# A change to a kernel

A Trainium2 kernel in Tile. Each change is traced through the code before it is run; then its result is given, and at the end why.

## The inputs

From the reference program:

~~~python
D_MODEL = 1024
BATCH = 1
SEQ = 256
DEPTH = 2
N_MIXERS = 3
GDN_DK = 128
GDN_DV = 128
GDN_HEADS = D_MODEL // GDN_DK
GDN_CONV = 4
GDN_CHUNK = 64
GDN_QK = GDN_HEADS * GDN_DK
GDN_V = GDN_HEADS * GDN_DV
GDN_IN = 2 * GDN_QK + 2 * GDN_V + 2 * GDN_HEADS
MOBA_DH = 128
MOBA_HEADS = D_MODEL // MOBA_DH
MOBA_BLOCK = 256
MOBA_TOPK = 3
MOBA_QBLOCK = 16
ROPE_THETA = 500000.0
ROPE_DIMS = MOBA_DH // 4
RET_DK = 256
RET_DV = 512
RET_HEADS = D_MODEL // RET_DK
RET_CHUNK = 128
XPOS_BASE = 10000.0
D_FF = ((8 * D_MODEL + 3 * 256 - 1) // (3 * 256)) * 256
DEEPNORM_ALPHA = (2 * DEPTH) ** 0.25
DEEPNORM_BETA = (8 * DEPTH) ** -0.25
LN_EPS = 1e-5
NORM_EPS = 1e-6
NEG_INF = -1e30
F32 = jnp.float32
kernel_name = 'hybrid_gdn_moba_retention_deepnorm'
_drawn_inputs = setup_inputs
def setup_inputs(seed: int = 0) -> dict:
    key = jax.random.key(seed)
    ks = jax.random.split(key, 24)
    n_a = len(range(0, DEPTH, N_MIXERS))
    n_b = len(range(1, DEPTH, N_MIXERS))
    n_c = len(range(2, DEPTH, N_MIXERS))
    def dense(k, shape, fan_in, gain=1.0):
        return jax.random.normal(k, shape, F32) * (gain * fan_in ** -0.5)
    def gain(k, shape):
        return 1.0 + 0.02 * jax.random.normal(k, shape, F32)
    x = jax.random.normal(ks[0], (BATCH, SEQ, D_MODEL), F32)
    a_w_in = dense(ks[1], (n_a, D_MODEL, GDN_IN), D_MODEL)
    a_conv = dense(ks[2], (n_a, GDN_CONV, 2 * GDN_QK + GDN_V), GDN_CONV)
    a_a_log = jnp.log(jax.random.uniform(ks[3], (n_a, GDN_HEADS), F32, 1.0, 16.0))
    dt = jnp.exp(jax.random.uniform(ks[4], (n_a, GDN_HEADS), F32, math.log(1e-3), math.log(1e-1)))
    a_dt_bias = dt + jnp.log(-jnp.expm1(-dt))
    a_norm_g = gain(ks[5], (n_a, GDN_DV))
    a_w_out = dense(ks[6], (n_a, GDN_V, D_MODEL), GDN_V, DEEPNORM_BETA)
    b_w_qkv = dense(ks[7], (n_b, D_MODEL, 3 * MOBA_HEADS * MOBA_DH), D_MODEL)
    b_w_out = dense(ks[8], (n_b, MOBA_HEADS * MOBA_DH, D_MODEL), MOBA_HEADS * MOBA_DH, DEEPNORM_BETA)
    c_w_in = dense(ks[9], (n_c, D_MODEL, 2 * RET_HEADS * RET_DK + 2 * RET_HEADS * RET_DV), D_MODEL)
    c_gn_g = gain(ks[10], (n_c, RET_HEADS * RET_DV))
    c_w_out = dense(ks[11], (n_c, RET_HEADS * RET_DV, D_MODEL), RET_HEADS * RET_DV, DEEPNORM_BETA)
    f_w13 = dense(ks[12], (DEPTH, D_MODEL, 2 * D_FF), D_MODEL)
    f_w2 = dense(ks[13], (DEPTH, D_FF, D_MODEL), D_FF, DEEPNORM_BETA)
    ln1_g = gain(ks[14], (DEPTH, D_MODEL))
    ln1_b = 0.02 * jax.random.normal(ks[15], (DEPTH, D_MODEL), F32)
    ln2_g = gain(ks[16], (DEPTH, D_MODEL))
    ln2_b = 0.02 * jax.random.normal(ks[17], (DEPTH, D_MODEL), F32)
    return {'x': x, 'a_w_in': a_w_in, 'a_conv': a_conv, 'a_a_log': a_a_log, 'a_dt_bias': a_dt_bias,
            'a_norm_g': a_norm_g, 'a_w_out': a_w_out, 'b_w_qkv': b_w_qkv, 'b_w_out': b_w_out,
            'c_w_in': c_w_in, 'c_gn_g': c_gn_g, 'c_w_out': c_w_out, 'f_w13': f_w13, 'f_w2': f_w2,
            'ln1_g': ln1_g, 'ln1_b': ln1_b, 'ln2_g': ln2_g, 'ln2_b': ln2_b}
def setup_inputs(seed=0):
    import zlib
    import numpy as np
    out = dict(_drawn_inputs(seed))
    spreads = {}
    factors = {'a_norm_g': 21.988}
    for name, (base, spread) in spreads.items():
        noise = np.random.default_rng([zlib.crc32(name.encode()), seed]).standard_normal(out[name].shape)
        drawn = base * np.exp(spread * noise) if base else spread * noise
        out[name] = jnp.asarray(drawn.astype(out[name].dtype))
    for name, factor in factors.items():
        out[name] = (out[name] * factor).astype(out[name].dtype)
    return out
~~~

## The kernel

This version passes the check below. Parts that the changes do not touch are left out, as marked.

~~~python
import heapq
import math
from collections import deque
from contextlib import ExitStack
import numpy as np
import concourse.bass as bass
import concourse.tile as tile
from concourse import mybir
from concourse._compat import with_exitstack
F32 = mybir.dt.float32
F32R = mybir.dt.float32r
AF = mybir.ActivationFunctionType
OP = mybir.AluOpType
AX = mybir.AxisListType
P = 128
D = 1024
SEQ = 256
NT = SEQ // P
KT = D // P
H = 8
HC = 2 * H
DFF = 2816
NFF = DFF // P
ALPHA = 4.0 ** 0.25
SCALE = 128.0 ** -0.5
NEG = -1e30
UCOLS = 1024
NB8 = 9
NT2 = 6
NRAW = 3
NHL = 9
NUNIT = 204
NWARM = 10
NSMALL = 40
LAT = 0.13
SLACK_PE = 0.0
DELTA = 0.1
EPS = 0.0
GET_PRIO = (3.5, 3.3), (4.5, 0), (12.5, 5.9), (17.0, 3.6), (18.0, 11.7)
LOAD_PRIO = 6.35
LOAD_LAG = 0.0
PR = dict(gates=2.5, decay=5.2, blocks=0, doubling=1, core=2.5, out0=3.2, z=1, k=2.6, q=4.0, v=1.4, late=3.0, ln=0, ffn=5.6, att=4.4)
POLL = "poll"
ORDER = "k0 k1 k2 k3 q0 q1 q2 q3 z0 v0 v1 v2 v3 z1"
PARTS = (0, 512), (512, 768), (768, 1024)
class Job:
    def __init__(self, gen=None, prio=0.0, t0=0.0):
        self.gen, self.prio, self.t0 = gen, prio, t0
        self.ops, self.end = deque(), {}
    def ready(self, eng, dep=True):
        t = self.t0
        for e, (cross, same) in self.end.items():
            if e == eng:
                t = max(t, same)
            elif dep:
                t = max(t, cross)
        return t
    def last(self):
        return max([self.t0] + [c for c, _ in self.end.values()])
class Clock:
    def __init__(self):
        self.t = dict(pe=0.0, act=0.0, dve=0.0, pool=0.0, sp=0.0, dma=0.0)
        self.main = self.cur = Job()
        self.main_pe = 0.0
        self.table = None
    def issue(self, j, eng, cost, fn, after=0.0, small=False, dep=True, xfer=None, lat=2.2):
        t = self.t
        cost = cost() if callable(cost) else cost
# ... lines 69 to 82 left out
    def now(self):
        return self.t["pe"]
class Slots:
    def __init__(self, tag, n):
        self.tag, self.free = tag, [(0.0, i) for i in range(n)]
        heapq.heapify(self.free)
def width(ap):
    return math.prod(ap.shape[1:])
def _first_use():
    tokens, features, both = 2.73, 2.88, 2.78
    ffn = [(8, tokens)] + ([(1, both)] * 4 + [(1, tokens)] * 2) * 7 + [(1, both)] * 8 + [(8, tokens)]
    f, t = [], 0.0
    for n, step in ([(4, tokens) if s[0] == "z" else (1, features) for s in ORDER.split() for _ in range(1 + (s[0] != "z"))]
                    + [(8, tokens)] + ffn + [(8, tokens)] + [(1, both)] * 16 + [(8, tokens)] + ffn):
        f += [t + step / 2 * k for k in range(n)]
        t += step * n
    return f
@with_exitstack
def trunk_kernel(ctx: ExitStack, tc: tile.TileContext, xT, xtok, wst, wgate, conv, alog, dtb,
                 normg, lnp, rope, out):
    nc = tc.nc
    cst = ctx.enter_context(tc.tile_pool(name="cst", bufs=1))
    wp = ctx.enter_context(tc.tile_pool(name="wp", bufs=1))
    big = ctx.enter_context(tc.tile_pool(name="big", bufs=1))
    wk = ctx.enter_context(tc.tile_pool(name="wk", bufs=2))
    psum = ctx.enter_context(tc.tile_pool(name="psum", bufs=1, space=bass.MemoryType.PSUM))
    dram = ctx.enter_context(tc.tile_pool(name="dram", bufs=1, space=bass.MemoryType.DRAM))
    ctx.enter_context(tc.manual_schedule())
    ck = Clock()
    T = ck.t
    done = {}
    def op(eng, cost, fn, after=0.0, **kw):
        if ck.cur.gen is None:
            return ck.issue(ck.cur, eng, cost, fn, after, **kw)
        ck.cur.ops.append((eng, cost, fn, kw))
    def then(fn):
        if ck.cur.gen is None:
            fn()
        else:
            ck.cur.ops.append((None, 0.0, fn, {}))
    def act(out_, in_, func=AF.Copy, after=0.0, **kw):
        base = 0.09 + 0.00083 * width(out_)
        base += 0.06 * any(not isinstance(kw.get(a, 1.0), float) for a in ("scale", "bias"))
        base += 0.095 * ("accum_out" in kw)
        def cost():
            if func in (AF.Exp, AF.Silu) and func != ck.table:
                ck.table = func
                return base + 1.3
            return base
        return op("act", cost, lambda: nc.scalar.activation(out_, in_, func, **kw), after)
    def dve(out_, cost, fn, after=0.0, **kw):
        return op("dve", cost, fn, after, small=width(out_) <= 300, **kw)
    def tt(out_, a, b, alu, after=0.0, rate=1.0):
        return dve(out_, 0.06 + 0.00105 * rate * width(out_), lambda: nc.vector.tensor_tensor(out_, a, b, op=alu), after)
    def stt(out_, a, s, b, op0, op1, **kw):
        dve(out_, 0.12 + 0.00105 * width(out_),
            lambda: nc.vector.scalar_tensor_tensor(out_, a, s, b, op0=op0, op1=op1), **kw)
    def ts(out_, a, s0, s1, op0, op1=None):
        kw = {} if op1 is None else dict(op1=op1)
        dve(out_, 0.08 + 0.0008 * width(out_), lambda: nc.vector.tensor_scalar(out_, a, s0, s1, op0=op0, **kw))
    def vcopy(out_, a):
        dve(out_, 0.06 + 0.0008 * width(out_), lambda: nc.vector.tensor_copy(out_, a))
    def recip(out_, a):
        dve(out_, 0.06 + 0.0065 * width(out_), lambda: nc.vector.reciprocal(out_, a))
    def vsum(out_, a):
        dve(out_, 0.06 + 0.00105 * width(a), lambda: nc.vector.tensor_reduce(out_, a, axis=AX.X, op=OP.add))
    def ptt(out_, a, b, alu):
        cost = max(1.0, 0.17 * width(out_) + 0.55) if alu == OP.pow else 0.15 + 0.0025 * width(out_)
        op("pool", cost, lambda: nc.gpsimd.tensor_tensor(out_, a, b, op=alu))
    def pts(out_, a, s0, s1, op0, op1=None):
        kw = {} if op1 is None else dict(op1=op1)
        op("pool", 0.15 + 0.0025 * width(out_), lambda: nc.gpsimd.tensor_scalar(out_, a, s0, s1, op0=op0, **kw))
    def pstt(out_, a, s, b, op0, op1):
        op("pool", 0.15 + 0.0025 * width(out_),
           lambda: nc.gpsimd.scalar_tensor_tensor(out_, a, s, b, op0=op0, op1=op1))
    def pmemset(out_, v):
        op("pool", 0.05 + 0.00085 * width(out_), lambda: nc.gpsimd.memset(out_, v))
    def select(out_, a, pattern, cmp, fill, mult):
        op("pool", 0.12 + 0.0015 * width(out_),
           lambda: nc.gpsimd.affine_select(out_, a, pattern=pattern, compare_op=cmp, fill=fill, base=0,
                                           channel_multiplier=mult))
    def mm(out_, lhs, rhs, start=True, stop=True, **kw):
        n = width(out_)
        if lhs.dtype == F32R:
            cost = 0.0126 + 0.000419 * n
        elif lhs.shape[0] < P:
            cost = 0.002 * n
        elif lhs.shape[1] <= 32:
            cost = 0.0005 * n
        else:
            cost = 0.008 + 0.00167 * max(n, 128)
        op("pe", cost, lambda: nc.tensor.matmul(out_, lhs, rhs, start=start, stop=stop, **kw))
    def transpose(out_, src):
        op("pe", 0.11, lambda: nc.tensor.transpose(out_, src, ident[:src.shape[0], :src.shape[0]]))
    def transposes(ps, parts):
        for j, src in enumerate(parts):
            transpose(ps[:, j], src)
    def dma(queue, dst, src, xfer=0.1):
        pool = queue is nc.gpsimd
        op("pool" if pool else "sp", 1.05 if pool else 0.1, lambda: queue.dma_start(dst, src), xfer=xfer)
    def split(hi, lo, src, after=0.0):
        tt(lo, src, hi.bitcast(F32), OP.subtract, act(hi, src, after=after))
    class Stream:
        def __init__(self):
            self.raw, self.hi, self.lo = {}, {}, {}
            self.loaded = self.piece = self.freed = 0
            self.late, self.first_at = [], {}
            self.arrive, self.ready, self.job = {}, {}, Job()
            self.pend = deque()
            self.first_use = _first_use()
            self.freet = {u - NHL: 0.0 for u in range(NHL)}
            self.pieces = [(u, a, b) for u in range(NUNIT)
                           for a, b in (((0, UCOLS // 2), (UCOLS // 2, UCOLS)) if u < NSMALL else ((0, UCOLS),))]
            self.pieces[1:3] = self.pieces[2:0:-1]
        def load(self):
            i = self.loaded
            self.loaded += 1
            self.raw[i] = wp.tile([P, 2 * UCOLS], F32, tag="raw", name=f"raw{i}", bufs=NRAW)
            t = self.pend.popleft() if self.pend else 0.0
            self.arrive[2 * i] = self.arrive[2 * i + 1] = ck.issue(
                self.job, "sp", 0.1, lambda: nc.sync.dma_start(self.raw[i], wst[i]), t, xfer=2.92, lat=1.1)
        def first(self, s, arrive):
            i, n = (0, 4) if s < 4 else (1, 2)
            if i >= self.loaded:
                self.loaded = i + 1
                self.raw[i] = wp.tile([P, 2 * UCOLS], F32, tag="raw", name=f"raw{i}", bufs=NRAW)
            c = slice(s % 4 * 2 * UCOLS // n, (s % 4 + 1) * 2 * UCOLS // n)
            nc.sync.dma_start(self.raw[i][:, c], wst[i, :, c])
            T["dma"] = arrive - 1.1
            self.first_at[s] = arrive
            if i:
                self.arrive[s - 2] = self.first_at[s]
        def lead(self, u):
            return self.first_use[u] - ck.main_pe
        def start(self):
            if self.piece >= len(self.pieces) or len(self.late) > 1:
                return 1e9
            u, a, b = self.pieces[self.piece]
            if u >= self.freed + NHL:
                return 1e9
            if u // 2 >= self.loaded:
                return 1e9
            return max(self.arrive[u] if u > 1 else self.first_at[2 * u + a * 2 // UCOLS], self.freet[u - NHL])
        def start_rest(self):
            return self.late[0][0] if self.late else 1e9
        def prio(self, u):
            lead = self.lead(u)
            return next((p for t, p in GET_PRIO if lead < t), 8.0)
        def head(self):
            u, a, b = self.pieces[self.piece]
            if a == 0:
                self.hi[u] = wp.tile([P, UCOLS], F32R, tag="hi", name=f"hi{u}", bufs=NHL)
                self.lo[u] = wp.tile([P, UCOLS], F32R, tag="lo", name=f"lo{u}", bufs=NHL)
            raw = self.raw[u // 2][:, u % 2 * UCOLS:(u % 2 + 1) * UCOLS]
            cur, ck.cur = ck.cur, self.job
            t = act(self.hi[u][:, a:b], raw[:, a:b], after=self.start())
            ck.cur = cur
            self.late.append((t, u, a, b, raw[:, a:b]))
            self.piece += 1
        def rest(self):
            t, u, a, b, raw = self.late.pop(0)
            cur, ck.cur = ck.cur, self.job
            t = tt(self.lo[u][:, a:b], raw, self.hi[u][:, a:b].bitcast(F32), OP.subtract, t)
            ck.cur = cur
            if b == UCOLS:
                self.ready[u] = t
                if u % 2 and 2 * (self.loaded + len(self.pend)) < NUNIT:
                    self.pend.append(t + LOAD_LAG)
        def get(self, u):
            while u not in self.ready:
                assert u < self.freed + NHL, (u, self.freed)
                if self.late:
                    self.rest()
                elif u // 2 >= self.loaded:
                    self.load()
                else:
                    self.head()
            ck.main.t0 = max(ck.main.t0, self.ready[u])
            return self.hi[u], self.lo[u]
        def free(self, n=1):
            for _ in range(n):
                del self.hi[self.freed], self.lo[self.freed]
                self.freet[self.freed] = ck.now + LAT
                self.freed += 1
    ws = Stream()
    jobs = []
    def spawn(gen, prio=3.0):
        then(lambda cur=ck.cur: jobs.append(Job(gen, prio, max(cur.last(), ck.now if cur is ck.main else 0.0))))
    def advance(j, polled):
# ... lines 272 to 285 left out
                def barrier(r=r):
                    j.t0 = j.last() + (r or 0.0)
                    j.end = {}
# ... lines 289 to 301 left out
    def tick():
        polled = set()
        while True:
            for j in list(jobs):
                if j not in polled and (not j.ops or j.ops[0][0] is None):
                    advance(j, polled)
            best = None
            for eng in ("pe", "act", "dve", "pool", "sp"):
                if eng != "pe" and T[eng] > ck.now + DELTA:
                    continue
                lim = ck.now + SLACK_PE if eng == "pe" else max(T[eng], ck.now) + EPS
                cand = [(j.prio, j.ready(eng, j.ops[0][3].get("dep", True)), n, j) for n, j in enumerate(jobs)
                        if j.ops and j.ops[0][0] == eng]
                if eng == "act":
                    if ws.piece < len(ws.pieces):
                        cand.append((ws.prio(ws.pieces[ws.piece][0]), ws.start(), -1, ws.head))
                elif eng == "dve" and ws.late:
                    cand.append((ws.prio(ws.late[0][1]), ws.start_rest(), -1, ws.rest))
                elif eng == "sp" and ws.pend:
                    cand.append((LOAD_PRIO, ws.pend[0], -1, ws.load))
                cand = [c for c in cand if c[1] <= lim]
                if cand:
                    best = min(cand, key=lambda c: c[:3])[3]
                    break
            if best is None:
                return
            if isinstance(best, Job):
                eng, cost, fn, kw = best.ops.popleft()
                ck.issue(best, eng, cost, fn, **kw)
            else:
                best()
    def mark(*names):
        def fn(j=ck.cur):
            for n in names:
                done[n] = j.last()
        then(fn)
    def wait(*names):
        while not all(n in done for n in names):
            yield POLL
        ck.cur.t0 = max([ck.cur.t0] + [done[n] for n in names])
    def idle(ready, what):
        n = 0
        while not ready():
            T["pe"] += 0.1
            tick()
            n += 1
            assert n < 2000, (what, ck.now, [(j.gen, j.ops) for j in jobs])
    def until(*names):
        idle(lambda: all(n in done and done[n] <= ck.now + 0.05 for n in names), names)
        ck.main.t0 = max([ck.main.t0] + [done[n] for n in names])
    slots = {"A": Slots("A", 4), "P": Slots("P", 4), "t2": Slots("t2", NT2), "at": Slots("at", 4)}
    owner = {}
    def take(tag, name):
        t, i = heapq.heappop(slots[tag].free)
        owner[name] = tag, i
        ck.cur.t0 = max(ck.cur.t0, t)
        return f"{tag}_{i}"
    def has(tag, keep=0):
        f = slots[tag].free
        return len(f) > keep and f[0][0] <= ck.now + 0.2
    def rel(*names):
        def fn(j=ck.cur):
            for name in names:
                tag, i = owner.pop(name)
                heapq.heappush(slots[tag].free, (j.last(), i))
        then(fn)
    def bank(tag, name):
        while not has(tag):
            yield POLL
        return psum.tile([P, 512], F32, tag=take(tag, name), name=name, bufs=1)
    def quad(tag, name):
        return (yield from bank(tag, name)).rearrange("p (a b) -> p a b", a=4)
    def main_bank(tag, name):
        idle(lambda: has(tag), name)
        return psum.tile([P, 512], F32, tag=take(tag, name), name=name, bufs=1)
    def t2(name, shape=(P, 512), keep=0):
        while not has("t2", keep):
            yield POLL
        return wk.tile(list(shape), F32, tag=take("t2", name), name=name, bufs=1)
    def b8(name, shape, dtype=F32):
        return big.tile(shape, dtype, tag="b8", name=name, bufs=NB8)
    ui = [0]
    def proj_w(ps):
        hi, lo = (c.rearrange("p (k c) -> p k c", c=P) for c in ws.get(ui[0]))
        for k in range(KT):
            for n, (a, b) in enumerate(((hi, xTh), (hi, xTl), (lo, xTh))):
                mm(ps, a[:, k], b[:, k], start=(k == n == 0), stop=(k == KT - 1 and n == 2))
            tick()
        ws.free()
        ui[0] += 1
    def proj_2(ps):
        hi, lo = (c.rearrange("p (k c) -> p k c", c=P) for c in ws.get(ui[0]))
        both, one = ps.rearrange("p a b -> p (a b)"), ps[:, 0]
        for k in range(KT):
            mm(both, hi[:, k], xT2[:, k].rearrange("p a b -> p (a b)"), start=(k == 0), stop=False)
            tick()
        for k in range(KT):
            mm(one, lo[:, k], xTh[:, k], start=False, stop=(k == KT - 1))
            tick()
        ws.free()
        ui[0] += 1
    def half_bank(name):
        return main_bank("P", name).rearrange("p (a b) -> p a b", a=2)
    def half_sum(s, ps, pname):
        act(s, ps[:, 1])
        yield
        tt(s, s, ps[:, 0], OP.add)
        rel(pname)
        yield
    def proj_x(ps, u, t):
        tk = slice(t * P, (t + 1) * P)
        n = 0
        for j in range(4):
            hi, lo = (c.rearrange("p (k c) -> p k c", c=512) for c in ws.get(u + j))
            for k in range(2):
                for a, b in ((xTh, hi), (xTl, hi), (xTh, lo)):
                    mm(ps, a[:, 2 * j + k, tk], b[:, k], start=(n == 0), stop=(n == 3 * KT - 1))
                    n += 1
                    tick()
            if t == 1:
                ws.free()
    def acc_out(acc, ot, unit, t, first, last, cols=None):
        tk = slice(t * P, (t + 1) * P)
        hi, lo = unit
        oh, ol = ot
        for n, a, b in cols or ((0, 0, 512), (1, 0, 512)):
            c = slice(n * 512 + a, n * 512 + b)
            for i, (x, w) in enumerate(((oh, hi), (ol, hi), (oh, lo))):
                mm(acc[t][n][:, a:b], x[:, tk], w[:, c], start=first and i == 0, stop=last and i == 2)
                tick()
    lnt = {}
    halves = [slice(0, 512), slice(512, 1024)]
    def ln_tiles(t, row):
        if row not in lnt:
            lnt[row] = load_gb(row), b8(f"y{row}", [P, 2, D])
        return lnt[row][0], lnt[row][1][:, t]
    def residual(t, hres, row, c):
        return lnt[row if hres is None else hres][1][:, t, c]
    def layer_norm(t, acc, names, hres, row, last=False):
        gb, y = ln_tiles(t, row)
        mv = wk.tile([P, 24], F32, tag="lnmv", name=f"lnmv{row}{t}", bufs=2)
        st = wk.tile([P, 4], F32, tag="lnst", name=f"lnst{row}{t}", bufs=2)
# ... lines 444 to 476 left out
    def ln_finish(t, row, n, y):
# ... lines 478 to 488 left out
        if n:
            yield from wait(("xn", row, t, 0), ("xn", row, t, 1))
            mark(("x", row, t))
    def finish_acc(acc, names, t, row, slabs, hres, last=False):
        spawn(layer_norm(t, acc, names, hres, row, last), PR["ln"])
        parts = PARTS if last and t == 1 else ((0, 512), (512, 1024))
        for n, (c0, c1) in enumerate(parts):
            cols = ((c0 // 512, c0 % 512, c0 % 512 + c1 - c0),)
            a = acc
            if last and t == 1:
                ps = main_bank("P", f"pl{n}")
                a = {t: [ps, ps]}
            for i, (ot, unit) in enumerate(slabs):
                acc_out(a, ot, unit, t, a is not acc and i == 0, i == len(slabs) - 1, cols)
            done["acc", row, t, n] = a[t][c0 // 512], ck.now + LAT
    def load_gb(row):
        gb = b8(f"gb{row}", [P, 2, D])
        dma(nc.sync, gb.rearrange("p a b -> p (a b)"),
            bass.AP(tensor=lnp.tensor, offset=lnp.offset + 2 * row * D, ap=[[0, P], [1, 2 * D]]), 2.92)
        return gb
    def new_acc(name, t):
        names = [f"{name}{t}{n}" for n in range(2)]
        return [main_bank("A", n) for n in names], names
    ones = cst.tile([P, P], F32, name="ones")
    nc.gpsimd.memset(ones, 1.0)
    pw = psum.tile([P, 512], F32, tag="A_3", name="pwarm", bufs=1)
    def warm(n):
        for _ in range(n):
            nc.tensor.matmul(pw[:, :P], ones, ones, start=True, stop=True)
    warm(NWARM)
    xraw = b8("xraw", [P, KT, SEQ])
    wg = cst.tile([P, KT, 32], F32, name="wg")
    xt = [4.1, 4.1, 5.1, 5.1, 6.5, 6.5, 7.5, 7.5]
    al = cst.tile([P, 2, H], F32, name="al")
    ea = cst.tile([P, H], F32, name="ea")
# ... lines 524 to 534 left out
    cw = cst.tile([P, 24, 4], F32, name="cw")
    nc.sync.dma_start(cw, conv)
    ws.load()
    ng = cst.tile([P, 1], F32, name="ng")
    nc.sync.dma_start(ng, normg)
    rp = cst.tile([64, 2, SEQ], F32, name="rp")
    nc.sync.dma_start(rp, rope)
    T.update(act=4.1, pe=0.0)
    ident = cst.tile([P, P], F32, name="ident")
    nc.gpsimd.affine_select(ident, ones, pattern=[[-1, P]], compare_op=OP.is_equal, fill=0.0, base=0,
                            channel_multiplier=1)
    sum4 = cst.tile([P, 16], F32, name="sum4")
# ... lines 547 to 550 left out
    upper = cst.tile([P, P], F32, name="upper")
    nc.gpsimd.affine_select(upper, ones, pattern=[[1, P]], compare_op=OP.is_ge, fill=0.0, base=0,
                            channel_multiplier=-1)
    phalf = cst.tile([P, HC], F32, name="phalf")
    nc.gpsimd.memset(phalf, 0.5)
    nhalf = cst.tile([P, HC], F32, name="nhalf")
    nc.gpsimd.memset(nhalf, -0.5)
    T["pool"] = 5.0
    cmask = cst.tile([P, 2 * P], F32, name="cmask")
    xT2 = big.tile([P, KT, 2, SEQ], F32R, tag="xT2", name="xT2", bufs=1)
    xTh, xTl = xT2[:, :, 0], xT2[:, :, 1]
    beta = cst.tile([P, H, 2], F32, name="beta")
    e2 = cst.tile([P, H, 2], F32, name="e2")
    e2f = e2.rearrange("p h c -> p (h c)")
    eg = cst.tile([P, H], F32, name="eg")
    bB = cst.tile([P, 16], F32, name="bB")
    big_t = {}
# ... lines 568 to 571 left out
    gT = cst.tile([P, 16, 16], F32, name="gT")
    tB = misc[:, 12:16].rearrange("p a b -> p (a b)")
    def gates(pg):
# ... lines 575 to 582 left out
        ba = cst.tile([P, 2, H, 2], F32, name="ba")
        vcopy(ba, pg2[:, :32].rearrange("p (c s h) -> p s h c", c=2, s=2))
        rel("pgate2")
        gt = cst.tile([P, 6, H, 2], F32, name="gt")
        xa, at, s2, acc = gt[:, 1], gt[:, 2], gt[:, 3], gt[:, 4]
# ... lines 588 to 590 left out
        act(at, at, AF.Exp, scale=-1.0)
        act(gt[:, 0], ba[:, 0], AF.Exp, scale=-1.0)
        act(ea, al[:, 0], AF.Exp)
        nea = cst.tile([P, H], F32, name="nea")
# ... lines 595 to 612 left out
        gg = cst.tile([P, H, 2], F32, name="gg")
# ... lines 614 to 622 left out
        gT = cst.tile([16, P], F32, name="gT")
        vcopy(gT, pc[0:16, 128:256])
        d1 = dram.tile([16, P], F32, name="d1")
        d2 = dram.tile([HC, P], F32, name="d2")
        grow = big_t["grow"] = b8("grow", [P, HC, P])
        dT = big_t["dT"] = b8("dT", [P, HC, P])
        dma(nc.sync, d1, gT)
        bT = cst.tile([16, P], F32, name="bT")
        vcopy(bT, pc[0:16, 256:384])
        ngc = cst.tile([P, 16], F32, name="ngc")
        ts(ngc, pc[:, 0:16], -1.0, None, OP.mult)
        tt(e2f, pc[:, 16:32], ngc, OP.add)
        rel("pcum")
        for j in range(4):
            spawn(decay(j, d1, ngc), PR["decay"])
        act(e2, e2, AF.Exp)
        act(eg, ngc.rearrange("p (h c) -> p h c", c=2)[:, :, 1], AF.Exp, scale=-1.0)
        mark("e2")
        yield from wait(*[("decay", j) for j in range(4)])
        g1 = grow.rearrange("p (h c) t -> p h c t", c=2)[:, :, 1]
        act(g1, g1, AF.Exp)
        mark("decay")
        yield
        dma(nc.gpsimd, d2, bT)
        yield
# ... lines 648 to 654 left out
        pmemset(xBT.rearrange("p a b -> p (a b)")[:, 0:256:17], 1.0)
        mark("gates")
        pmemset(cmask, 0.0)
        select(cmask[:, P:], cmask[:, P:], [[-1, P]], OP.is_ge, NEG, 1)
    def decay(j, d1, ngc):
        grow, dT = big_t["grow"], big_t["dT"]
        c = slice(4 * j, 4 * j + 4)
        dma(nc.sync, grow[:, c].rearrange("p a b -> p (a b)"),
            bass.AP(tensor=d1.tensor, offset=d1.offset + 512 * j, ap=[[0, P], [1, 512]]), 0.95)
        yield
        select(dT[:, c], grow[:, c], [[0, 4], [1, P]], OP.is_ge, NEG, -1)
        for i in range(c.start, c.stop):
            act(dT[:, i], dT[:, i], AF.Exp, bias=ngc[:, i:i + 1])
        mark(("decay", j))
    def conv_silu(dst, ps, pname, ft0, name):
        y = yield from t2(f"cy{name}", (P, 2, SEQ))
        for f in range(2):
            act(y[:, f], ps[:, f], AF.Copy, scale=cw[:, ft0 + f, 3:4])
        yield
        for s in (1, 2, 3):
            for f in range(2):
                w = cw[:, ft0 + f]
                stt(y[:, f, s:], ps[:, f, :SEQ - s], w[:, 3 - s:4 - s], y[:, f, s:], OP.mult, OP.add)
            if s == 3:
                rel(pname)
            yield
        then(lambda j=ck.cur: setattr(j, "prio", j.prio + PR["late"]))
        yield from wait("decay")
        act(dst, y, AF.Silu)
        rel(f"cy{name}")
        yield
    def to_tokens(src, name):
        ps = yield from quad("A", name)
        transposes(ps, [src[:, i // 2, (i % 2) * P:(i % 2 + 1) * P] for i in range(4)])
        return ps
    def sumsq(ps, ss, j, name):
        for i in range(4):
            sq = wk.tile([P, P], F32, tag="sq", name=f"sq{name}{i}")
            act(sq, ps[:, i], AF.Square, accum_out=ss[:, 4 * j + i:4 * j + i + 1])
    kT = b8("kT", [P, H, SEQ])
    ssk = cst.tile([P, HC], F32, name="ssk")
    ssq = cst.tile([P, HC], F32, name="ssq")
    nk = cst.tile([P, HC], F32, name="nk")
    eq = cst.tile([P, HC], F32, name="eq")
    l21 = cst.tile([P, 16, 16], F32, name="l21")
    dG, dX, dXT = (dram.tile([HC, 4, 32, 32], F32, name=n) for n in ("dG", "dX", "dXT"))
    def place(d, r, c, w=16):
        return bass.AP(tensor=d.tensor, offset=d.offset + 32 * r + c, ap=[[1024, 64], [32, 16], [1, w]])
    def keys(j, ps, pname):
# ... lines 704 to 708 left out
        for i in range(4):
            kc = kT[:, 2 * j + i // 2, (i % 2) * P:(i % 2 + 1) * P]
            mm(pg[:, i], kc, kc)
        yield
        gdT = big_t["gdT"]
        tt(gdT[:, 4 * j:4 * j + 4], pg, big_t["dT"][:, 4 * j:4 * j + 4], OP.mult)
        rel(f"gram{j}")
        mark(("gd", j))
        if j == 3:
            spawn(blocks(), PR["blocks"])
        pt = yield from to_tokens(kT[:, 2 * j:2 * j + 2], f"ptk{j}")
        yield
# ... lines 721 to 725 left out
        if j == 3:
            yield from wait(*[("ssk", i) for i in range(4)])
            ts(nk, ssk, 1e-6, None, OP.add)
            yield
            ptt(nk, nk, phalf, OP.pow)
            mark("nk")
    def load_l21():
        yield from wait("gates")
        for h in range(2):
            dma(nc.sync, l21[64 * h:64 * h + 64], place(dG, 0, 16), 0.4)
        mark("l21")
        yield
    def out_diag(out32):
        out32(nc.sync, dX, (0, 16), (0, 16), xB)
        out32(nc.sync, dXT, (0, 16), (0, 16), xBT)
        mark("diag")
        yield
    def blocks():
        gdT = big_t["gdT"]
        yield from wait("gates", *[("gd", j) for j in range(4)])
        for b in range(4):
            r = slice(32 * b, 32 * b + 32)
# ... lines 748 to 756 left out
        cB = cst.tile([P, 2, 16], F32, name="cB")
# ... lines 758 to 764 left out
        def sub(t, r, c, n, ap):
            a = t[:, r, c:c + 1]
            return bass.AP(tensor=a.tensor, offset=a.offset, ap=[list(a.ap[0])] + ap)
# ... lines 768 to 780 left out
        def out32(q, d, r, c, src):
            for h in range(2):
                t = src[64 * h:64 * h + 64]
                dma(q, bass.AP(tensor=d.tensor, offset=d.offset + 32 * r[h] + c[h],
                               ap=[[1024, 64], [32, t.shape[1]], [1, t.shape[2]]]), t, 0.65)
# ... lines 786 to 796 left out
        yield
        yield from wait("l21")
        act(gT, l21.rearrange("p a b -> p b a"))
        yield
# ... lines 801 to 814 left out
        yield
        yield from wait("diag")
        Xc = big_t["Xc"] = tB.rearrange("p (a b) -> p a b", a=16)
        Vc = big_t["Vc"] = w.rearrange("p (a b) -> p a b", a=16)
# ... lines 819 to 826 left out
    def diagonal(Xc, Vc):
        X, V = big_t["X"], big_t["V"]
        for b in (0, 32):
            act(X[b:b + 32, :, b:b + 32], Xc[b:b + 32])
        for b in (64, 96, 0, 32):
            act(V[b:b + 32, :, b:b + 32], Vc[b:b + 32])
        yield from wait(("lv32", 0), ("lv32", 1))
        rel("wa")
        mark("diagonal")
    def doubling(G):
        gdT, X, V, Xc, Vc = (big_t[n] for n in ("gdT", "X", "V", "Xc", "Vc"))
        c = slice(8 * G, 8 * G + 8)
        py = (yield from bank("A", f"py{G}"))[:, :256].rearrange("p (a b) -> p a b", a=8)
# ... lines 840 to 861 left out
        yield
        yield from wait("diagonal")
        py = (yield from bank("A", f"py64{G}")).rearrange("p (a b) -> p a b", a=8)
        for i in range(8):
# ... lines 866 to 881 left out
    def mm4(tag, name, lhs, rhs):
        ps = yield from quad(tag, name)
        for i in range(4):
            mm(ps[:, i], lhs[:, i], rhs[:, i])
        return ps
    def queries(j, ps, pname):
        if j == 0:
            big_t["qT"] = b8("qT", [P, H, SEQ])
            big_t["aT"] = big_t["dT"]
        qT, aT = big_t["qT"], big_t["aT"]
        yield from conv_silu(qT[:, 2 * j:2 * j + 2], ps, pname, 2 * j, f"q{j}")
        pt = yield from to_tokens(qT[:, 2 * j:2 * j + 2], f"ptq{j}")
        yield
        sumsq(pt, ssq, j, f"q{j}")
        rel(f"ptq{j}")
        yield from wait(("gd", j))
        pa = yield from quad("A", f"pa{j}")
        for i in range(4):
            c = slice((i % 2) * P, (i % 2 + 1) * P)
            mm(pa[:, i], kT[:, 2 * j + i // 2, c], qT[:, 2 * j + i // 2, c])
        yield
        tt(aT[:, 4 * j:4 * j + 4], pa, big_t["dT"][:, 4 * j:4 * j + 4], OP.mult)
        rel(f"pa{j}")
        g1 = big_t["grow"].rearrange("p (h c) t -> p h c t", c=2)[:, 2 * j:2 * j + 2, 1]
# ... lines 906 to 908 left out
        if j == 3:
            yield from wait("nk", *[("q", i) for i in range(4)])
            ts(eq, ssq, 1e-6, 128.0 * 1e-6, OP.add, OP.mult)
            mark("q")
    def values(j, ps, pname):
        vt = yield from t2(f"vt{j}", (P, 2, SEQ))
        yield from conv_silu(vt, ps, pname, 16 + 2 * j, f"v{j}")
        yield from wait("nk", "q")
        pt = yield from to_tokens(vt, f"ptv{j}")
        rel(f"vt{j}")
        yield
        if "nv" not in big_t:
            big_t["nv"] = b8("nv", [P, HC, P])
        for i in range(4):
            act(big_t["nv"][:, 4 * j + i], pt[:, i], scale=nk[:, 4 * j + i:4 * j + i + 1])
        rel(f"ptv{j}")
        mark(("nv", j))
    ms = cst.tile([P, 3, 2, H], F32, name="ms")
    eqv = eq.rearrange("p (h c) -> p c h", c=2)
    oT = {}
    def core(G):
        hs = slice(4 * G, 4 * G + 4)
        yield from wait(("nv", 2 * G), ("nv", 2 * G + 1), ("V", 2 * G), ("V", 2 * G + 1))
        Vv, Av, nvv = (t.rearrange("p (h c) t -> p c h t", c=2) for t in (big_t["V"], big_t["aT"], big_t["nv"]))
        k1, q1 = kT[:, hs, P:], big_t["qT"][:, hs, P:]
        zz = big_t["zz"]
        def sb(name, pname, ps, **kw):
            yield
            t = yield from t2(f"{name}{G}", (P, 4, P))
            act(t, ps, **kw)
            rel(pname)
            return t
        def fin(c, pname, ps):
            for i in range(4):
                sq = wk.tile([P, P], F32, tag="sq", name=f"so{G}{c}{i}")
                act(sq, ps[:, i], AF.Square, accum_out=ms[:, 0, c, 4 * G + i:4 * G + i + 1])
            yield
            stt(ms[:, 1, c, hs], ms[:, 0, c, hs], 1.0 / 128, eqv[:, c, hs], OP.mult, OP.add)
            yield
            ptt(ms[:, 2, c, hs], ms[:, 1, c, hs], nhalf[:, :4], OP.pow)
            yield
            yield from wait(("z", G, c))
            for i in range(4):
                h = 4 * G + i
                z = zz[:, c, h * P:(h + 1) * P]
                stt(z, ps[:, i], ms[:, 2, c, h:h + 1], z, OP.mult, OP.mult)
            rel(pname)
            spawn(gate_out(G, c), PR["core"])
        def out0(u0):
            po0 = yield from mm4("A", f"po0{G}", Av[:, 0, hs], u0)
            rel(f"u0{G}")
            yield from fin(0, f"po0{G}", po0)
# ... lines 961 to 982 left out
        for i in range(4):
            mm(po[:, i], q1[:, i], s1[:, i], start=True, stop=False)
            mm(po[:, i], Av[:, 1, 4 * G + i], u1[:, i], start=False, stop=True)
        rel(f"s1{G}", f"u1{G}")
        mark(("core", G))
        yield
        yield from fin(1, f"po1{G}", po)
    def gates_z(G, t, pz):
        if "zz" not in big_t:
            big_t["zz"] = b8("zz", [P, 2, D])
        yield from wait("decay")
        act(big_t["zz"][:, t, 512 * G:512 * G + 512], pz, AF.Silu)
        rel(f"pz{G}{t}")
        mark(("z", G, t))
    def gate_out(G, t):
        yield from wait(*[("V", j) for j in range(4)])
        if "oTh" not in oT:
            oT["oTh"] = b8("oTh", [P, KT, SEQ], F32R)
            oT["oTl"] = b8("oTl", [P, KT, SEQ], F32R)
        zz = big_t["zz"]
# ... lines 1003 to 1013 left out
    def load_res():
        yield from wait(("core", 0), ("core", 1))
        y = b8("y0", [P, 2, D])
        dma(nc.sync, y, xtok, 2.92)
        lnt[0] = load_gb(0), y
        yield
        mark("res")
    pg = main_bank("A", "pgate")
    first_ps = main_bank("P", "pckeys0").rearrange("p (a b) -> p a b", a=2)
    def first_step(u, n):
        hi, lo = (c[u].rearrange("p (k c) -> p k c", c=P) for c in (ws.hi, ws.lo))
        for i, (a, b) in enumerate(((hi, xTh), (hi, xTl), (lo, xTh))):
            for k in (2 * n, 2 * n + 1):
                mm(first_ps[:, u], a[:, k], b[:, k], start=u == k == i == 0, stop=k == KT - 1 and i == 2,
                   skip_group_check=True)
    first_ready = []
    for n in range(4):
        c = slice(2 * n, 2 * n + 2)
        order = [lambda: split(xTh[:, c], xTl[:, c], xraw[:, c], xt[2 * n])]
        for w in [(), (0, 1)][n % 2 == 0]:
            order.append(lambda: (ws.head(), ws.rest()))
        if n == 2:
            order[:2] = order[1::-1]
        for fn in order:
            fn()
        for u in range(2):
            if n == 3 and u == 0:
                for k in range(KT):
                    c = 32 * (k % 4)
                    mm(pg[c:c + 32, :SEQ], wg[:, k], xraw[:, k], start=(k < 4), stop=(k >= 4))
                spawn(gates(pg), PR["gates"])
            first_step(u, n)
    ck.main.t0 = T["dve"] + LAT
    for u in range(2):
        ws.get(u)
        ws.free()
    ui[0] = 2
    for part in ORDER.split():
        which, j = dict(k=keys, q=queries, v=values, z=None)[part[0]], int(part[1])
        if which is None:
# ... lines 1054 to 1067 left out
    spawn(load_res())
    def out_proj_norm(ot, hres, row, order, name):
        acc, names, seen, slabs = {}, {}, [0] * KT, []
        for t, k in order:
# ... lines 1072 to 1089 left out
        ui[0] += KT
    def ffn(li, hres, row, last=False):
        hts = {}
        def ht(f):
            if f // 4 not in hts:
                hts[f // 4] = b8(f"ht{li}_{f}", [P, 2, 4, SEQ], F32R)
            t = hts[f // 4]
            return t[:, 0, f % 4], t[:, 1, f % 4]
# ... lines 1098 to 1139 left out
        def ff(f):
            ps = []
            for j in range(2):
                ps.append(half_bank(f"pf{li}{f}{j}"))
                proj_2(ps[j])
            spawn(act_mul(f, ps), PR["ffn"])
# ... lines 1146 to 1176 left out
    def keep_v(t, G, pv):
        act(vv[:, t, 512 * G:512 * G + 512], pv)
        rel(f"pv{t}{G}")
        mark(("vv", t, G))
        yield
# ... lines 1182 to 1190 left out
    def attention(h, ps):
        while not has("at"):
            yield POLL
        w = big.tile([P, 4, 512], F32, tag="b8", name=f"at{h}", bufs=NB8)
# ... lines 1195 to 1212 left out
        mx = wk.tile([P, 8], F32, tag="mx", name=f"mx{h}", bufs=4)
# ... lines 1214 to 1252 left out
    ffn(1, 2, 3, last=True)
    idle(lambda: not jobs, "end")
def _units(w):
    k, n = w.shape[0] // P, w.shape[1] // P
    return list(w.reshape(k, P, n, P).transpose(2, 1, 0, 3).reshape(n, P, k * P))
def _units_x(w):
    return list(w.reshape(4, 2, P, 512).transpose(0, 2, 1, 3).reshape(4, P, 2 * 512))
def _weights(i):
# ... lines 1261 to 1266 left out
    u += list(i["a_w_out"][0].reshape(KT, P, D))
    def ffn(l):
        w13, w2 = i["f_w13"][l], i["f_w2"][l].reshape(NFF, P, D)
        g, v = _units(w13[:, :DFF]), _units(w13[:, DFF:])
        c = _units_x(w13[:, :512]) + _units_x(w13[:, DFF:DFF + 512])
        for p in range(9):
            c += [g[4 + 2 * p], v[4 + 2 * p], g[5 + 2 * p], v[5 + 2 * p]]
            if p < 7:
                c += [w2[2 * p], w2[2 * p + 1]]
        return c + list(w2[14:])
# ... lines 1277 to 1279 left out
    order = np.r_[0:16, 32:48, 16:32, 48:P]
# ... lines 1281 to 1285 left out
def _rope():
    half = 16
    inv = np.power(np.float32(500000.0), -np.arange(half, dtype=np.float32) / np.float32(half)).astype(np.float32)
    ang = np.arange(SEQ, dtype=np.float32)[None, :] * inv[:, None]
    c, s = np.cos(ang).astype(np.float32), np.sin(ang).astype(np.float32)
    one, zero = np.ones_like(c), np.zeros_like(c)
    return np.ascontiguousarray(np.stack([np.concatenate([c, one, c, one]), np.concatenate([-s, zero, s, zero])], 1))
def kernel(**inputs):
# ... lines 1294 to 1312 left out
    args = [nc.dram_tensor(k, v.shape, F32, kind="ExternalInput").ap() for k, v in arrays.items()]
    out = nc.dram_tensor("out_0_dram", (SEQ, D), F32, kind="ExternalOutput").ap()
# ... lines 1315 to 1319 left out
~~~

## The check

Each version is built for the chip and then run in the instruction-level simulator with its race detector on. The run must end, and the outputs must be finite and agree with the reference within bounds. A version can fail by a data race, a semaphore race, a deadlock, NaN or inf, wrong values, a read of memory that it has not written, or a refusal by the build. The simulator fills memory that was never written with NaN and refuses most reads of bytes that still belong to an earlier tile. Tile gives a tile its slot at its first write; tiles of one tag take their slots in the order in which the code first writes them, while other ready work may be reordered; a deadlock over slots is found when the kernel is built. The race detector takes semaphore waits and drains, with what follows from them, as order. Queue order serves between TensorE's matmuls and transposes, except in the row-tile case below; on another engine it does not order a compute instruction's write after an earlier compute instruction's read, whatever the distance. It also counts as data races, when nothing orders them, two engines on one PSUM bank and 32-partition quadrant, reads included; two matmuls from different row tiles of one tiling mode into one bank and quadrant; and two Pool instructions in which different Q7 cores both read or both write the same 16 partitions, the cores being counted from each operand's start partition. A wait on an engine's compute instruction covers its earlier compute instructions. Most reads of SBUF or PSUM bytes last written under another tensor's name are refused, padding included.

## Change 1, to the kernel above

~~~diff
--- before.py
+++ after.py
@@ -30,7 +30,7 @@
 NRAW = 3
 NHL = 9
 NUNIT = 204
-NWARM = 10
+NWARM = 8
 NSMALL = 40
 LAT = 0.13
 SLACK_PE = 0.0
@@ -39,7 +39,7 @@
 GET_PRIO = (3.5, 3.3), (4.5, 0), (12.5, 5.9), (17.0, 3.6), (18.0, 11.7)
 LOAD_PRIO = 6.35
 LOAD_LAG = 0.0
-PR = dict(gates=2.5, decay=5.2, blocks=0, doubling=1, core=2.5, out0=3.2, z=1, k=2.6, q=4.0, v=1.4, late=3.0, ln=0, ffn=5.6, att=4.4)
+PR = dict(gates=2.5, decay=5.2, blocks=0, doubling=1, mask=3, core=2.5, out0=3.2, z=1, k=2.6, q=4.0, v=1.4, late=3.0, ln=0, ffn=5.6, att=4.4)
 POLL = "poll"
 ORDER = "k0 k1 k2 k3 q0 q1 q2 q3 z0 v0 v1 v2 v3 z1"
 PARTS = (0, 512), (512, 768), (768, 1024)
@@ -123,7 +123,7 @@
     def act(out_, in_, func=AF.Copy, after=0.0, **kw):
         base = 0.09 + 0.00083 * width(out_)
         base += 0.06 * any(not isinstance(kw.get(a, 1.0), float) for a in ("scale", "bias"))
-        base += 0.095 * ("accum_out" in kw)
+        base += 0.095 * ("accum_out" in kw) + 0.035 * (not isinstance(kw.get("bias", 1.0), float))
         def cost():
             if func in (AF.Exp, AF.Silu) and func != ck.table:
                 ck.table = func
@@ -158,7 +158,7 @@
     def pmemset(out_, v):
         op("pool", 0.05 + 0.00085 * width(out_), lambda: nc.gpsimd.memset(out_, v))
     def select(out_, a, pattern, cmp, fill, mult):
-        op("pool", 0.12 + 0.0015 * width(out_),
+        op("pool", 0.12 + 0.00205 * width(out_),
            lambda: nc.gpsimd.affine_select(out_, a, pattern=pattern, compare_op=cmp, fill=fill, base=0,
                                            channel_multiplier=mult))
     def mm(out_, lhs, rhs, start=True, stop=True, **kw):
@@ -186,14 +186,14 @@
         def __init__(self):
             self.raw, self.hi, self.lo = {}, {}, {}
             self.loaded = self.piece = self.freed = 0
-            self.late, self.first_at = [], {}
+            self.late, self.first_at, self.held = [], {}, 0
             self.arrive, self.ready, self.job = {}, {}, Job()
             self.pend = deque()
             self.first_use = _first_use()
             self.freet = {u - NHL: 0.0 for u in range(NHL)}
             self.pieces = [(u, a, b) for u in range(NUNIT)
                            for a, b in (((0, UCOLS // 2), (UCOLS // 2, UCOLS)) if u < NSMALL else ((0, UCOLS),))]
-            self.pieces[1:3] = self.pieces[2:0:-1]
+            self.pieces[:4] = self.pieces[1:4:2]
         def load(self):
             i = self.loaded
             self.loaded += 1
@@ -230,7 +230,7 @@
             return next((p for t, p in GET_PRIO if lead < t), 8.0)
         def head(self):
             u, a, b = self.pieces[self.piece]
-            if a == 0:
+            if u not in self.hi:
                 self.hi[u] = wp.tile([P, UCOLS], F32R, tag="hi", name=f"hi{u}", bufs=NHL)
                 self.lo[u] = wp.tile([P, UCOLS], F32R, tag="lo", name=f"lo{u}", bufs=NHL)
             raw = self.raw[u // 2][:, u % 2 * UCOLS:(u % 2 + 1) * UCOLS]
@@ -317,7 +317,7 @@
                         cand.append((ws.prio(ws.pieces[ws.piece][0]), ws.start(), -1, ws.head))
                 elif eng == "dve" and ws.late:
                     cand.append((ws.prio(ws.late[0][1]), ws.start_rest(), -1, ws.rest))
-                elif eng == "sp" and ws.pend:
+                elif eng == "sp" and ws.pend and not ws.held:
                     cand.append((LOAD_PRIO, ws.pend[0], -1, ws.load))
                 cand = [c for c in cand if c[1] <= lim]
                 if cand:
@@ -627,6 +627,7 @@
         grow = big_t["grow"] = b8("grow", [P, HC, P])
         dT = big_t["dT"] = b8("dT", [P, HC, P])
         dma(nc.sync, d1, gT)
+        then(lambda: setattr(ws, "held", 4))
         bT = cst.tile([16, P], F32, name="bT")
         vcopy(bT, pc[0:16, 256:384])
         ngc = cst.tile([P, 16], F32, name="ngc")
@@ -638,10 +639,6 @@
         act(e2, e2, AF.Exp)
         act(eg, ngc.rearrange("p (h c) -> p h c", c=2)[:, :, 1], AF.Exp, scale=-1.0)
         mark("e2")
-        yield from wait(*[("decay", j) for j in range(4)])
-        g1 = grow.rearrange("p (h c) t -> p h c t", c=2)[:, :, 1]
-        act(g1, g1, AF.Exp)
-        mark("decay")
         yield
         dma(nc.gpsimd, d2, bT)
         yield
@@ -656,15 +653,20 @@
         mark("gates")
         pmemset(cmask, 0.0)
         select(cmask[:, P:], cmask[:, P:], [[-1, P]], OP.is_ge, NEG, 1)
+        yield from wait(*[("decay", j) for j in range(4)])
+        g1 = grow.rearrange("p (h c) t -> p h c t", c=2)[:, :, 1]
+        act(g1, g1, AF.Exp)
+        mark("decay")
+        yield
     def decay(j, d1, ngc):
         grow, dT = big_t["grow"], big_t["dT"]
         c = slice(4 * j, 4 * j + 4)
         dma(nc.sync, grow[:, c].rearrange("p a b -> p (a b)"),
             bass.AP(tensor=d1.tensor, offset=d1.offset + 512 * j, ap=[[0, P], [1, 512]]), 0.95)
-        yield
-        select(dT[:, c], grow[:, c], [[0, 4], [1, P]], OP.is_ge, NEG, -1)
+        then(lambda: setattr(ws, "held", ws.held - 1))
+        yield
         for i in range(c.start, c.stop):
-            act(dT[:, i], dT[:, i], AF.Exp, bias=ngc[:, i:i + 1])
+            act(dT[:, i], grow[:, i], AF.Exp, bias=ngc[:, i:i + 1])
         mark(("decay", j))
     def conv_silu(dst, ps, pname, ft0, name):
         y = yield from t2(f"cy{name}", (P, 2, SEQ))
@@ -691,6 +693,7 @@
         for i in range(4):
             sq = wk.tile([P, P], F32, tag="sq", name=f"sq{name}{i}")
             act(sq, ps[:, i], AF.Square, accum_out=ss[:, 4 * j + i:4 * j + i + 1])
+    z_first = ORDER.index("z0") < ORDER.index("v0")
     kT = b8("kT", [P, H, SEQ])
     ssk = cst.tile([P, HC], F32, name="ssk")
     ssq = cst.tile([P, HC], F32, name="ssq")
@@ -714,6 +717,7 @@
         tt(gdT[:, 4 * j:4 * j + 4], pg, big_t["dT"][:, 4 * j:4 * j + 4], OP.mult)
         rel(f"gram{j}")
         mark(("gd", j))
+        spawn(causal(j), PR["mask"])
         if j == 3:
             spawn(blocks(), PR["blocks"])
         pt = yield from to_tokens(kT[:, 2 * j:2 * j + 2], f"ptk{j}")
@@ -729,6 +733,11 @@
             yield
             ptt(nk, nk, phalf, OP.pow)
             mark("nk")
+    def causal(j):
+        yield from wait(("gd", j), "gates")
+        dT = big_t["dT"][:, 4 * j:4 * j + 4]
+        select(dT, dT, [[0, 4], [1, P]], OP.is_ge, 0.0, -1)
+        mark(("causal", j))
     def load_l21():
         yield from wait("gates")
         for h in range(2):
@@ -894,7 +903,7 @@
         yield
         sumsq(pt, ssq, j, f"q{j}")
         rel(f"ptq{j}")
-        yield from wait(("gd", j))
+        yield from wait(("gd", j), ("causal", j))
         pa = yield from quad("A", f"pa{j}")
         for i in range(4):
             c = slice((i % 2) * P, (i % 2 + 1) * P)
@@ -913,7 +922,7 @@
     def values(j, ps, pname):
         vt = yield from t2(f"vt{j}", (P, 2, SEQ))
         yield from conv_silu(vt, ps, pname, 16 + 2 * j, f"v{j}")
-        yield from wait("nk", "q")
+        yield from wait("nk", *["q"] * z_first)
         pt = yield from to_tokens(vt, f"ptv{j}")
         rel(f"vt{j}")
         yield
@@ -931,7 +940,6 @@
         yield from wait(("nv", 2 * G), ("nv", 2 * G + 1), ("V", 2 * G), ("V", 2 * G + 1))
         Vv, Av, nvv = (t.rearrange("p (h c) t -> p c h t", c=2) for t in (big_t["V"], big_t["aT"], big_t["nv"]))
         k1, q1 = kT[:, hs, P:], big_t["qT"][:, hs, P:]
-        zz = big_t["zz"]
         def sb(name, pname, ps, **kw):
             yield
             t = yield from t2(f"{name}{G}", (P, 4, P))
@@ -948,6 +956,7 @@
             ptt(ms[:, 2, c, hs], ms[:, 1, c, hs], nhalf[:, :4], OP.pow)
             yield
             yield from wait(("z", G, c))
+            zz = big_t["zz"]
             for i in range(4):
                 h = 4 * G + i
                 z = zz[:, c, h * P:(h + 1) * P]
@@ -988,9 +997,9 @@
         yield
         yield from fin(1, f"po1{G}", po)
     def gates_z(G, t, pz):
+        yield from wait("decay", *["q"] * (not z_first))
         if "zz" not in big_t:
             big_t["zz"] = b8("zz", [P, 2, D])
-        yield from wait("decay")
         act(big_t["zz"][:, t, 512 * G:512 * G + 512], pz, AF.Silu)
         rel(f"pz{G}{t}")
         mark(("z", G, t))
@@ -1021,27 +1030,42 @@
     pg = main_bank("A", "pgate")
     first_ps = main_bank("P", "pckeys0").rearrange("p (a b) -> p a b", a=2)
     def first_step(u, n):
+        raw = ws.raw[0][:, u * UCOLS:(u + 1) * UCOLS].rearrange("p (k c) -> p k c", c=P)
+        for k in (2 * n, 2 * n + 1) if n < 2 else ():
+            mm(first_ps[:, u], raw[:, k], xraw[:, k], start=u == k == 0, stop=False, skip_group_check=True)
+        if n < 2:
+            return
         hi, lo = (c[u].rearrange("p (k c) -> p k c", c=P) for c in (ws.hi, ws.lo))
         for i, (a, b) in enumerate(((hi, xTh), (hi, xTl), (lo, xTh))):
             for k in (2 * n, 2 * n + 1):
-                mm(first_ps[:, u], a[:, k], b[:, k], start=u == k == i == 0, stop=k == KT - 1 and i == 2,
-                   skip_group_check=True)
-    first_ready = []
+                mm(first_ps[:, u], a[:, k], b[:, k], start=False, stop=k == KT - 1 and i == 2, skip_group_check=True)
+                if n == 3:
+                    tick()
+    at = {}
+    def made(name):
+        at[name] = T["dve"] + LAT - 0.48
+    def x_part(n):
+        c = slice(2 * n, 2 * n + 2)
+        split(xTh[:, c], xTl[:, c], xraw[:, c], xt[2 * n])
+        made(("x", n))
+    def w_part(u):
+        ws.head()
+        ws.rest()
+        made(("w", u))
+    x_part(0)
+    x_part(1)
+    w_part(0)
+    x_part(2)
+    w_part(1)
+    x_part(3)
     for n in range(4):
-        c = slice(2 * n, 2 * n + 2)
-        order = [lambda: split(xTh[:, c], xTl[:, c], xraw[:, c], xt[2 * n])]
-        for w in [(), (0, 1)][n % 2 == 0]:
-            order.append(lambda: (ws.head(), ws.rest()))
-        if n == 2:
-            order[:2] = order[1::-1]
-        for fn in order:
-            fn()
         for u in range(2):
             if n == 3 and u == 0:
                 for k in range(KT):
                     c = 32 * (k % 4)
                     mm(pg[c:c + 32, :SEQ], wg[:, k], xraw[:, k], start=(k < 4), stop=(k >= 4))
                 spawn(gates(pg), PR["gates"])
+            ck.main.t0 = max(xt[2 * n], ws.first_at[2 * u]) if n < 2 else max(at["x", n], at["w", u])
             first_step(u, n)
     ck.main.t0 = T["dve"] + LAT
     for u in range(2):
~~~

### Trace

1. The hunks, in order.
   - `NWARM` 10 to 8; a `mask` priority; cost constants for `act` and `select`.
   - `Stream`: a `held` counter; the first four pieces become two; `head` allocates on `u not in self.hi`.
   - `tick`: the SP load is gated by `held`.
   - `gates`: sets `held` to 4; the Exp on `g1` and `mark("decay")` move to its end.
   - `decay`: no select; Exp reads `grow` and writes `dT` [P,4,128].
   - `causal(j)`: Pool select in place on `dT`, fill 0.0, spawned in `keys`; `queries` waits for it.
   - `values`, `core`, `gates_z`: the `q` wait and the creation and lookup of `zz` move.
   - Start-up: k 0..3 of units 0 and 1 run in plain fp32 from `raw[0]` and `xraw`, and ticks occur at n == 3.

2. Warm-up. Eight matmuls into `pwarm` on `A_3` instead of ten. Nothing reads `pwarm` in the printed code. The cost constants move only the modelled clock, so they can reorder code but remove no dependency.

3. Pieces. The first four after the old initial construction are (0,0,512), (0,512,1024), (1,0,512), (1,512,1024). `self.pieces[1:4:2]` keeps (0,512,1024) and (1,512,1024). Do the unwritten halves of `hi0` and `lo0` get read? `first_step` returns for n < 2 before it looks at `ws.hi`. With n = 2 and 3, k is 4..7, so columns 512..1023, exactly those written. `ready[u]` is set because `b == UCOLS`, so `get(0)` and `get(1)` return at once. `free` then deletes existing keys, since `if u not in self.hi` allocated them. No unwritten half is read.

4. `raw[0]` columns. For u = 1, n = 1, k = 2,3: columns 1024 + 256..511, which is quarter s = 2 of `first`: columns 1024..1535. For u = 0, s = 0 covers 0..511. The modelled start uses `first_at[2*u]`, matching. The calls of `first` are left out, but the passing code reads the same tile through `head`; the operand is F32, legal for TensorE from SBUF, and `wg` with `xraw` is another such pair.

5. PSUM flags in `first_ps`, one bank, [P,2,256] = 2 KiB. u = 0, k = 0: `start` True clears the bank's bits. u = 1, k = 0: False, bits clear on columns 256..511, so it overwrites. All later ones add. At n = 2 every `start` is False, which adds to the fp32 partial sums. The Trainium skill's PSUM page allows exactly this: first_mm only on the first matmul in the bank, with disjoint columns. The last is k = 7, i = 2 with stop. The sum covers k 0..3 in fp32 and 4..7 in three parts: complete, each once.

6. The new ticks at n == 3. Could a load overwrite `raw[0]` before the fp32 matmuls have been written in the code? `w_part(1)` appends to `pend`, but after it only `tick` or `get` calls `load`; the first tick occurs in n == 3, after every n < 2 matmul. `raw3` therefore follows all readers of `raw0`, and Tile supplies that wait. `gates` is spawned after the `pg` matmuls, so its reads follow them. Jobs run inside the tick take other PSUM slots, because `pckeys0` is still owned.

7. `held`. Can it stall the stream? It is set to 4 after the `d1` DMA; the four `decay` jobs are spawned later in the same op queue, and each lowers it once after its DMA. It cannot be lowered before it is set. If the main path needs a unit earlier, `get` calls `self.load()` without testing `held`. At that point earlier units have been split, so the tile three back has its readers written. No circular wait.

8. Moving `decay`. `gates` issues the `d2` work, marks `gates`, then waits for four `decay` marks. Those jobs need only SP and ScalarE. `conv_silu` may hold all six `t2` slots while waiting for `decay`; printed `gates` takes none. Lines 648 to 654 are left out. The Exp on `g1` writes `grow`; the four readers in `decay` are marked first, so all of them precede it in code, and the dependency is drawn from there.

9. `decay` data. `grow` is fully loaded per j: 4 × 128 columns from `d1`. Exp writes all 512 columns of `dT` per j, the first write under that name. ScalarE takes a [P,1] bias. `ngc` is ready before the spawn.

10. Values in the noncausal triangle. Previously the fill was NEG, so Exp gave 0. Now for t < p the value is exp(gc[t] − gc[p]), a positive exponent. With A up to 16 and a step up to about 0.1 from the bias, 128 tokens can sum above 88, so overflow to inf is possible in a head with both large; a typical head sums to a few tens or less. The inputs' draw is not on the page, so neither is certain.

11. Who reads that triangle? `keys` multiplies it into `gdT`. `causal` then replaces it in `dT` by a predicate (t − p ≥ 0 kept, else 0.0), not a product, so an inf would vanish. The diagonal is kept as before. `queries` waits for `("causal", j)` before writing `aT`, the same buffer. `gdT` keeps the large values. Printed consumers: `load_l21` takes rows 0..15, columns 16..31 of `dG`, which is the causal side. The reads in `blocks` (748 to 796) and `doubling` (840 to 881) are left out. A triangular solve need not read the other side, yet a matmul over a whole block would spoil the result. This stays open.

12. `causal` ordering. It waits for `gd`, marked after the `tt` that reads `dT`, so the Pool write follows the VectorE read through Tile's dependency. The Pool operand is SBUF, in place, same partitions, so each Q7 core touches its own 16. It needs `gates`, which depends on neither `gd` nor `causal` in the printed lines. `queries` waits on it holding `qT`, and its `ptq` bank has been released, so no slot cycle forms.

13. `zz`. `z0` precedes `v0` in `ORDER`, so `z_first` is True: `values` still waits for `q`, and `gates_z` waits only for `decay`. `zz` is created after that wait, guarded by name; its first write already came after `decay` before the change. `fin` looks it up after `wait(("z", G, c))`, which implies the key exists. `core` no longer reads it early. Names `at` and `made` collide with nothing printed: `gates` has its own local `at`.

14. Weighing. Slots, banks, order and coverage all close. The riskiest new access is the `gdT` product with unmasked `dT`; its `dT` side is closed by `select(dT, dT, [[0, 4], [1, P]], OP.is_ge, 0.0, -1)` with the wait in `queries`, and its `gdT` side only by the printed causal-side read in `load_l21`. The forecast is a pass, with inf or NaN from the unmasked exponentials as the main alternative.

Verdict before the run: it passes the check (chance of passing: 64 in 100).

### Result

The version produced NaN or inf.

~~~text
NonfiniteError: dt.float32@grow_347_set+1536:[[2048, 128], [1, 128]]_acted has 1268 nonfinite elements, 7.7392578125%
~~~

## Trying a fix

Step 10 found this overflow. Offset 1536 in rows of 2048 is `grow[:, 12]`, read by `decay(3)`'s Exp; 1268 of its 128 × 128 results are nonfinite. A finite argument is needed before Exp; `dT` can first hold a penalty made from `upper`, without Pool or another tile.

~~~diff
--- before.py
+++ after.py
@@ -667,5 +667,8 @@
         yield
         for i in range(c.start, c.stop):
-            act(dT[:, i], grow[:, i], AF.Exp, bias=ngc[:, i:i + 1])
+            ts(dT[:, i], upper, -1.0, -NEG, OP.add, OP.mult)
+        tt(dT[:, c], dT[:, c], grow[:, c], OP.add)
+        for i in range(c.start, c.stop):
+            act(dT[:, i], dT[:, i], AF.Exp, bias=ngc[:, i:i + 1])
         mark(("decay", j))
     def conv_silu(dst, ps, pname, ft0, name):
~~~

The penalty is 0 where t ≥ p and -1e30 elsewhere, so Exp gives the earlier causal values and zeros elsewhere, and `gdT` holds no unmasked products. `causal` then rewrites zeros, while Pool stays out of `decay`. No tile is added. Five VectorE instructions per `j` shift the modelled order, so slots in left-out code are the main remaining risk, along with the new place of `decay` in `gates`. Chance of passing: 85 in 100.

The patched version passed the check.

The run confirms that masking the argument before Exp cures the overflow. A finite argument alone was not what Exp needed: a finite argument above about 88.7 still overflows, and the mask replaces the large ones. It does not test the new start-up or `held` alone, and the patched version was not run on a chip. The patch gives up the unmasked Exp: one `ts` per slice of `dT` and one `tt` for each four slices now stand before it. `causal` now only rewrites zeros, so it and the wait for `("causal", j)` in `queries` look removable, which was not run.

## Why change 1 failed

The deciding rule is the check's: a version fails by "NaN or inf", and the message shows that this covers the result of an activation inside the kernel, not only the outputs. Before the change, the `select` with fill `NEG` ahead of Exp kept the exponents of the noncausal side out.

On a chip, `causal` would clean `dT`, but `gdT` would keep what the large values gave. Its consumers are partly left out, so harm is unsettled and not run.

The trace in hindsight. Steps 10 and 11 met the fault, and step 14 weighed it wrongly. Step 10 took the upper ends of the printed distributions but set them against "a typical head". The largest difference within 128 tokens spans 127 steps, and at those ends 16 × 0.1 × 127 = 203.2, far above 88.7, before any contribution from the projection. With eight heads drawn, one head past the limit was a serious prospect; the exact draw of the seed was missing, and the lines of `gates` that form the step are left out.

Step 11 wrote that "an inf would vanish" because `causal` uses a predicate. That holds for `dT` after the select, but the Exp output exists earlier, and the check refuses inf on the way as well as in outputs. Step 11 also saw that `gdT` kept the large values, yet step 14 took the read in `load_l21` as the closure of that side, although step 11 had left the other readers open. The patched version masks before both Exp and that product, so it does not settle what those readers would tolerate.

To carry over. When a causal mask moves from before an Exp to after it, bound the exponent on the masked side from the printed input ranges. Under a check that refuses inf in the result of an activation inside the kernel, a later overwrite of that result with zero does not help.
